# Rebalancing DVE work in the first stage: order of pool tiles against scaling and Strassen sums, ACT/DVE split in the pool projection, and a DMA transpose for one more token tile

A Trainium2 kernel in raw Bass for eight cores, reviewed for correctness before it was run.

## The reference

~~~python
import jax, jax.numpy as jnp
from jax import lax
import numpy as np
D_MODEL = 2048
BATCH = 2
SEQ = 4096
DEPTH = 1
CHUNK = 64
SGU_BLOCK = 128
D_SGU = D_MODEL // 2
SGU_HEADS = 8
SGU_HEAD_DIM = D_SGU // SGU_HEADS
D_POOL = D_MODEL // 2
POOL_WINDOWS = (2, 4, 8, 16)
POOL_GROUPS = len(POOL_WINDOWS)
POOL_GROUP_DIM = D_POOL // POOL_GROUPS
D_FF = -(-8 * D_MODEL // (3 * 256)) * 256
D_IN = 2 * D_SGU + D_POOL + 2 * D_MODEL
EPS = 1e-6
kernel_name = "hybrid_sgu_pool_gated_block"
def rms_norm(x, g):
    xf = x.astype(jnp.float32)
    y = xf * lax.rsqrt(jnp.mean(xf * xf, axis=-1, keepdims=True) + EPS)
    return (y * g.astype(jnp.float32)).astype(x.dtype)
def layer_norm(x, g, b):
    xf = x.astype(jnp.float32)
    mu = jnp.mean(xf, axis=-1, keepdims=True)
    xc = xf - mu
    y = xc * lax.rsqrt(jnp.mean(xc * xc, axis=-1, keepdims=True) + EPS)
    return (y * g.astype(jnp.float32) + b.astype(jnp.float32)).astype(x.dtype)
def sgu_mixer(u, v, ln_g, ln_b, w_s, b_s):
    bsz, s, _ = v.shape
    nb = s // SGU_BLOCK
    v = layer_norm(v, ln_g, ln_b)
    idx = jnp.arange(SGU_BLOCK)
    mask = (idx[:, None] // CHUNK) >= (idx[None, :] // CHUNK)
    w = jnp.where(mask[None], w_s, 0)
    vb = v.reshape(bsz, nb, SGU_BLOCK, SGU_HEADS, SGU_HEAD_DIM)
    mixed = jnp.einsum('hij,bnjhd->bnihd', w, vb) + b_s.T[None, None, :, :, None]
    return u * mixed.reshape(bsz, s, D_SGU)
def pool_mixer(p, w_pool, scale):
    bsz, s, _ = p.shape
    pf = p.astype(jnp.float32)
    c = jnp.cumsum(pf, axis=1)
    count = jnp.arange(1, s + 1, dtype=jnp.float32)
    means = []
    for gi, w in enumerate(POOL_WINDOWS):
        cg = c[..., gi * POOL_GROUP_DIM:(gi + 1) * POOL_GROUP_DIM]
        lag = jnp.pad(cg[:, :s - w], ((0, 0), (w, 0), (0, 0)))
        means.append((cg - lag) / jnp.minimum(count, w)[None, :, None])
    pooled = (jnp.concatenate(means, axis=-1) - pf).astype(p.dtype)
    pooled = pooled.reshape(bsz, s, POOL_GROUPS, POOL_GROUP_DIM)
    y = jnp.einsum('bsgc,gcd->bsgd', pooled, w_pool).reshape(bsz, s, D_POOL)
    return y * scale
def setup_inputs(seed: int = 0) -> dict:
    key = jax.random.key(seed)
    ks = jax.random.split(key, 20)
    f32 = jnp.float32
    def nrm(k, shape, fan_in):
        return jax.random.normal(k, shape, f32) * (fan_in ** -0.5)
    def gain(k, shape):
        return 1.0 + 0.02 * jax.random.normal(k, shape, f32)
    L = DEPTH
    return {
        "x": jax.random.normal(ks[0], (BATCH, SEQ, D_MODEL), f32),
        "norm1_pre": gain(ks[1], (L, D_MODEL)),
        "w_in": nrm(ks[2], (L, D_MODEL, D_IN), D_MODEL),
        "v_ln_g": gain(ks[3], (L, D_SGU)),
        "v_ln_b": 0.02 * jax.random.normal(ks[4], (L, D_SGU), f32),
        "sgu_w": nrm(ks[5], (L, SGU_HEADS, SGU_BLOCK, SGU_BLOCK), SGU_BLOCK),
        "sgu_b": gain(ks[6], (L, SGU_HEADS, SGU_BLOCK)),
        "pool_w": nrm(ks[7], (L, POOL_GROUPS, POOL_GROUP_DIM, POOL_GROUP_DIM), POOL_GROUP_DIM),
        "pool_scale": gain(ks[8], (L, D_POOL)),
        "w_a_out": nrm(ks[9], (L, D_SGU, D_MODEL), D_SGU),
        "w_b_out": nrm(ks[10], (L, D_POOL, D_MODEL), D_POOL),
        "w_mix_out": nrm(ks[11], (L, D_MODEL, D_MODEL), D_MODEL),
        "norm1_post": gain(ks[12], (L, D_MODEL)),
        "norm2_pre": gain(ks[13], (L, D_MODEL)),
        "w_ffn_gate": nrm(ks[14], (L, D_MODEL, D_FF), D_MODEL),
        "w_ffn_up": nrm(ks[15], (L, D_MODEL, D_FF), D_MODEL),
        "w_ffn_down": nrm(ks[16], (L, D_FF, D_MODEL), D_FF),
        "norm2_post": gain(ks[17], (L, D_MODEL)),
    }
def reference(x, norm1_pre, w_in, v_ln_g, v_ln_b, sgu_w, sgu_b, pool_w, pool_scale,
              w_a_out, w_b_out, w_mix_out, norm1_post, norm2_pre, w_ffn_gate,
              w_ffn_up, w_ffn_down, norm2_post):
    s1 = D_SGU
    s2 = 2 * D_SGU
    s3 = s2 + D_POOL
    s4 = s3 + D_MODEL
    for l in range(DEPTH):
        h = rms_norm(x, norm1_pre[l])
        z = jnp.einsum('bsd,de->bse', h, w_in[l])
        uv = jax.nn.gelu(z[..., :s2], approximate=False)
        u, v = uv[..., :s1], uv[..., s1:]
        p = z[..., s2:s3]
        gate_a = jax.nn.sigmoid(z[..., s3:s4])
        gate_b = jax.nn.sigmoid(z[..., s4:])
        y_a = sgu_mixer(u, v, v_ln_g[l], v_ln_b[l], sgu_w[l], sgu_b[l])
        y_b = pool_mixer(p, pool_w[l], pool_scale[l])
        merged = (gate_a * jnp.einsum('bsc,cd->bsd', y_a, w_a_out[l])
                  + gate_b * jnp.einsum('bsc,cd->bsd', y_b, w_b_out[l]))
        mix_out = jnp.einsum('bsd,de->bse', merged, w_mix_out[l])
        x = x + rms_norm(mix_out, norm1_post[l])
        h = rms_norm(x, norm2_pre[l])
        hid = (jax.nn.silu(jnp.einsum('bsd,df->bsf', h, w_ffn_gate[l]))
               * jnp.einsum('bsd,df->bsf', h, w_ffn_up[l]))
        ffn_out = jnp.einsum('bsf,fd->bsd', hid, w_ffn_down[l])
        x = x + rms_norm(ffn_out, norm2_post[l])
    return x
~~~

## The kernel before

This version passed the check below.

Parts that the change does not touch are left out, as marked.

~~~python
import contextlib
import numpy as np
import ml_dtypes
import concourse.bass as bass
import concourse.mybir as mybir
from concourse.bass_utils import run_bass_kernel_spmd
F32 = mybir.dt.float32
BF16 = mybir.dt.bfloat16
U8 = mybir.dt.uint8
AF = mybir.ActivationFunctionType
ALU = mybir.AluOpType
ESZ = {F32: 4, BF16: 2, U8: 1}
D = 2048
DS = 1024
DFF = 5632
NFC = DFF // 128
EPS = 1e-6
NCORES = 8
TOK = 1024
HT = 512
HALO = 16
ARENA_BYTES = 212736
GRAN = 256
# ... lines 24 to 34 left out
class Sched:
# ... lines 36 to 38 left out
    def res(self, x):
# ... lines 40 to 58 left out
        if sp == "sb" and fine and lo >= fine[0] and hi <= fine[1]:
            return [("st", i) for i in range(lo // 4, (hi - 1) // 4 + 1)]
        if dims and dims[-1][0] == 1:
            run = dims[-1][1]
            outer = dims[:-1]
        else:
            run, outer = 1, dims
        nruns = 1
        for st, cnt in outer:
            nruns *= cnt
        if outer and nruns <= 512 and all(st >= 0 for st, _ in outer):
            out = set()
            offs = [0]
# ... lines 72 to 79 left out
    def add(self, eng, fn, reads=(), writes=(), dma=False, group=None, after=()):
        R, W = [], []
# ... lines 82 to 86 left out
        if dma:
            op.key = group if group is not None else ("k", eng) + tuple(W[0])
        op.after = list(after)
        op.idx = len(self.ops)
        self.ops.append(op)
        return op
    def analyze(self):
        last_w, readers = {}, {}
        for i, op in enumerate(self.ops):
# ... lines 96 to 119 left out
            for d, kinds in deps.items():
                if d == i:
                    continue
                dop = self.ops[d]
                if dop.dma and op.dma and dop.group is not None and dop.group == op.group:
                    need = False
                elif dop.dma or op.dma:
                    need = True
                elif dop.eng == op.eng:
                    need = op.eng != "pe" and bool(kinds - {"PSRAR"})
                else:
                    need = True
                if need:
                    op.deps.append(d)
                    dop.signal = True
    def emit(self, sems_ctx):
# ... lines 136 to 152 left out
        for op in self.ops:
            if op.dma and op.group is not None:
                op.sigval = group_total[op.sem]
        semh = {}
# ... lines 157 to 162 left out
        def run(engname, e):
            waited = {}
            for op in per_eng.get(engname, []):
# ... lines 166 to 177 left out
                if op.signal:
                    ins.then_inc(semh[op.sem], 16 if op.dma else 1)
        return run
K = 1024
def build_program():
    nc = bass.Bass("TRN2", target_bir_lowering=False)
    def din(name, shape, dt=F32):
        return nc.dram_tensor(name, list(shape), dt, kind="ExternalInput").ap()
# ... lines 186 to 205 left out
    out_d = nc.dram_tensor("out", [TOK, D], F32, kind="ExternalOutput").ap()
    x1_d = [nc.dram_tensor(f"x1_{t}", [128, D], F32, kind="Internal").ap() for t in range(8)]
    with contextlib.ExitStack() as es:
        arena_t = es.enter_context(nc.sbuf_tensor("arena", [128, ARENA_BYTES], U8))
        psum_t = es.enter_context(nc.psum_tensor("psum", [128, 8, 512], F32))
        S = Sched(nc)
        def at(off, nbytes, dtype, pattern=None, **kw):
            off, nbytes = int(off), int(nbytes)
            assert 0 <= off and off + nbytes <= ARENA_BYTES, (off, nbytes)
            v = arena_t[:, off:off + nbytes].bitcast(dtype)
            return v.rearrange(pattern, **kw) if pattern else v
        class Region:
            def __init__(self, lo, hi):
# ... lines 219 to 229 left out
        bank_seq = list(range(8))
        def nb():
            b = bank_seq[bank_ctr[0]]
            bank_ctr[0] = (bank_ctr[0] + 1) % 8
# ... lines 234 to 276 left out
        wmix = [at(o * K, 16 * K, BF16, "p (k n) -> p k n", k=16) for o in (34, 50, 66, 82)]
        gsums = [at((98 + 8 * i) * K, 8 * K, BF16, "p (k n) -> p k n", k=8) for i in range(3)]
        rawB = [at((170.5 + 8 * i) * K, 8 * K, BF16, "p (f h m) -> p f h m", f=2, h=2) for i in range(2)]
        wab = [at(o * K, 4 * K, BF16, "p (k n) -> p k n", k=16) for o in (122, 126)]
        gp1 = at(190.5 * K, 8 * K, F32)
        hq = [[hT[:, 8 * a:8 * a + 8, HT * b:HT * b + HT] for b in range(2)] for a in range(2)]
        h2q = [[at((98 + 16 * kh + 8 * th) * K, 8 * K, BF16, "p (k n) -> p k n", k=8) for th in range(2)]
               for kh in range(2)]
        hid = [at(o * K, 44 * K, BF16, "p (t f n) -> p t f n", t=4, f=NFC) for o in (34, 130)]
        clw = [at((2 + 8 * i) * K, 8 * K, BF16, "p (k n) -> p k n", k=32) for i in range(2)]
# ... lines 287 to 295 left out
        def stage_A():
            L = HALO + TOK
            XS = 4352
# ... lines 299 to 306 left out
            R = Region(170.5 * K, 199 * K)
# ... lines 308 to 315 left out
            R = Region(206.5 * K, 207.5 * K)
# ... lines 317 to 325 left out
            for kc in range(16):
                dma("pool", wA[kc], w_pA[kc], after=[loads[kc - 6]] if kc >= 6 else [])
            for i in range(4):
                dma("pool", ringA[i], w_pB[i], after=[loads[13 if i == 0 else 14]])
            for ct in range(2):
                dma("pool", Wv[:, ct], w_v[ct], after=[loads[15]])
# ... lines 332 to 349 left out
            slot_of = {4: 0, 5: 1, 6: 2, 7: 3, 0: 4, 1: 5, 2: 6, 3: 7}
            def pool_tile(c):
                g = c // 2
                w = 2 << g
# ... lines 354 to 373 left out
                S.add("dve", lambda e, cur=cur: e.scalar_tensor_tensor(
                    out=pooledT[:, c, :], in0=cur[:, HALO:], scalar=1.0 / w, in1=p_[:, HALO:],
                    op0=ALU.mult, op1=ALU.subtract),
                    reads=[cur, p_], writes=[pooledT[:, c, :]])
                S.add("dve", lambda e, cur=cur: e.tensor_tensor(
                    out=t16, in0=cur[:, HALO:2 * HALO], in1=invf[:, g, :], op=ALU.mult),
                    reads=[cur, invf], writes=[t16])
                S.add("dve", lambda e: e.tensor_tensor(
                    out=pooledT[:, c, 0:HALO], in0=t16, in1=p_[:, HALO:2 * HALO], op=ALU.subtract),
                    reads=[t16, p_], writes=[pooledT[:, c, 0:HALO]])
            banks4 = {c: (nb(), nb()) for c in (4, 5, 6, 7)}
            for kc in range(16):
                x_ = xs[kc]
                g_ = g1T[:, kc:kc + 1]
                sq_ = acc if kc == 0 else sq[kc % 2]
                S.add("dve", lambda e, kc=kc, x_=x_, g_=g_: e.tensor_scalar(
                    out=hT[:, kc, :], in0=x_[:, HALO:], scalar1=g_, scalar2=None, op0=ALU.mult),
# ... lines 391 to 410 left out
            for j, c in enumerate((4, 5, 6, 7)):
                if j == 1:
                    bh = nb()
                    for jj in range(4):
                        fn = halo_mm(bh, jj, lambda kc, jj=jj: wA[kc][:, jj * 128:(jj + 1) * 128])
                        S.add("pe", fn, reads=wA + [hTh], writes=[PS(bh)])
                for hf in range(2):
                    dstp = pj[slot_of[c]][:, HALO + hf * HT: HALO + (hf + 1) * HT]
                    if j < 2 and hf == 1:
                        S.add("dve", lambda e, b1=banks4[c][hf], d=dstp: e.tensor_copy(out=d, in_=PS(b1)),
                              reads=[PS(banks4[c][hf])], writes=[dstp])
                    else:
                        S.add("act", lambda e, b1=banks4[c][hf], d=dstp: e.activation(out=d, in_=PS(b1), func=AF.Copy),
                              reads=[PS(banks4[c][hf])], writes=[dstp])
            def p_half(c, hf):
                slot = ringA[c]
                b1 = nb()
                def mmp(e):
                    ins = None
# ... lines 430 to 435 left out
            def p_halo(c):
                slot = ringA[c]
                b2 = nb()
                S.add("pe", halo_mm(b2, 0, lambda kc: slot[:, kc, :]), reads=[slot, hTh], writes=[PS(b2)])
                return b2
            b00 = p_half(0, 0)
            bcol = nb()
            def mmcol(e):
                ins = None
                for t in range(9):
                    lo, n = (0, HALO) if t == 8 else (HALO + t * 128, 128)
                    ins = e.matmul(PS(bcol)[0:n, t:t + 1], lhsT=acc[:, lo:lo + n], rhs=ones[:, 0:1],
                                   start=True, stop=True)
# ... lines 449 to 460 left out
            for t in range(9):
                n = HALO if t == 8 else 128
                S.add("dve", lambda e, t=t, n=n: e.tensor_scalar(
                    out=diag[t][0:n, 0:n], in0=identf[0:n, 0:n], scalar1=rcol[0:n, t:t + 1], scalar2=None,
# ... lines 465 to 470 left out
            for c in (1, 2):
                halves[c, 0] = p_half(c, 0)
            bb = [nb(), nb(), nb()]
            def mmbc(e):
                ins = None
# ... lines 476 to 484 left out
                S.add("act", lambda e: e.activation(out=d_, in_=PS(b), func=AF.Copy), reads=[PS(b)], writes=[d_])
            for c in range(3):
                half_out(c, 0)
            for i in range(2):
                S.add("act", lambda e, i=i: e.activation(out=rstd_bc[:, i * 512:(i + 1) * 512], in_=PS(bb[i]),
                                                         func=AF.Copy),
                      reads=[PS(bb[i])], writes=[rstd_bc[:, i * 512:(i + 1) * 512]])
            S.add("act", lambda e: e.activation(out=rsh, in_=PS(bb[2])[:, 0:HALO], func=AF.Copy),
                  reads=[PS(bb[2])], writes=[rsh])
            def scale_half(hf):
                r_ = rstd_bc[:, hf * HT:(hf + 1) * HT]
                for k in range(0, 16, 4):
                    h_ = hT[:, k:k + 4, hf * HT:(hf + 1) * HT]
                    S.add("dve", lambda e, h_=h_: e.tensor_tensor(
                        out=h_, in0=h_, in1=r_.rearrange("p (o n) -> p o n", o=1).to_broadcast([128, 4, HT]),
                        op=ALU.mult), reads=[h_, r_], writes=[h_])
            halves[3, 0] = p_half(3, 0)
            half_out(3, 0)
            scale_half(0)
            pool_tile(4)
            for c in range(4):
                halves[c, 1] = p_half(c, 1)
                b = p_halo(c)
                half_out(c, 1)
                d_ = pj[slot_of[c]][:, 0:HALO]
                S.add("act", lambda e, b=b, d_=d_: e.activation(out=d_, in_=PS(b)[:, 0:HALO], func=AF.Copy),
                      reads=[PS(b)], writes=[d_])
            scale_half(1)
            pool_tile(5)
            dma("sp", sgub, sgub_d)
            pair = {}
            def v_stats(tb):
                if tb % 2 == 0:
                    pair["mv"], pair["rs"] = st(4), st(2)
                vgj, mv, bst = vg[tb % 4], pair["mv"], st(12)
                for ct in range(2):
                    b = nb()
                    def mmv(e, ct=ct, b=b):
                        ins = None
                        for kc in range(16):
                            ins = e.matmul(PS(b), lhsT=hT[:, kc, tb * 128:(tb + 1) * 128],
                                           rhs=Wv[:, ct, kc, :], start=(kc == 0), stop=(kc == 15))
                        return ins
                    S.add("pe", mmv, reads=[hT[:, :, tb * 128:(tb + 1) * 128], Wv[:, ct]], writes=[PS(b)])
                    dstv = vgj[:, ct * 512:(ct + 1) * 512]
                    S.add("act", lambda e, b=b, d=dstv: e.activation(out=d, in_=PS(b), func=AF.Gelu),
                          reads=[PS(b)], writes=[dstv])
                    S.add("dve", lambda e, d=dstv, o=bst[:, ct * 6:(ct + 1) * 6]: e.bn_stats(out=o, in_=d),
                          reads=[dstv], writes=[bst[:, ct * 6:(ct + 1) * 6]])
                o_ = mv[:, 2 * (tb % 2):2 * (tb % 2) + 2]
                S.add("dve", lambda e: e.bn_aggr(out=o_, in_=bst), reads=[bst], writes=[o_])
            def v_norm(tb, mv, rs):
                S.add("dve", lambda e: e.tensor_scalar(out=rs, in0=mv[:, 1:4:2], scalar1=EPS, scalar2=None, op0=ALU.add),
                      reads=[mv], writes=[rs])
                S.add("act", lambda e: e.activation(out=rs, in_=rs, func=AF.Sqrt), reads=[rs], writes=[rs])
                S.add("dve", lambda e: e.reciprocal(out=rs, in_=rs), reads=[rs], writes=[rs])
                for t in (tb, tb + 1):
                    S.add("dve", lambda e, t=t: e.tensor_scalar(
                        out=v_ln[:, t, :], in0=vg[t % 4], scalar1=mv[:, 2 * (t - tb):2 * (t - tb) + 1],
                        scalar2=rs[:, t - tb:t - tb + 1], op0=ALU.subtract, op1=ALU.mult),
                        reads=[vg[t % 4], mv, rs], writes=[v_ln[:, t, :]])
            prev = None
            for tb in range(8):
                v_stats(tb)
                if tb % 2 == 0 and prev is not None:
                    v_norm(*prev)
                if tb in (2, 4, 6):
                    pool_tile({2: 6, 4: 7, 6: 0}[tb])
                if tb % 2 == 1:
                    prev = (tb - 1, pair["mv"], pair["rs"])
                if tb == 3:
                    S.add("dve", lambda e: e.memset(sgwT[64:128, :, 0:64], 0.0), reads=[], writes=[sgwT])
                if tb == 5:
                    rb_ = [nb(), nb()]
                    for i in range(2):
                        S.add("pe", lambda e, i=i: e.matmul(PS(rb_[i]), lhsT=onesb, rhs=sgwT[:, 4 * i:4 * i + 4, :],
                                                            start=True, stop=True),
                              reads=[onesb, sgwT], writes=[PS(rb_[i])])
                    for h in range(8):
                        c_ = sgub[:, h, :]
                        S.add("dve", lambda e, h=h, c_=c_: e.scalar_tensor_tensor(
                            out=c_, in0=PS(rb_[h // 4])[:, (h % 4) * 128:(h % 4 + 1) * 128], scalar=lnbT[:, h:h + 1],
                            in1=c_, op0=ALU.mult, op1=ALU.add),
                            reads=[PS(rb_[h // 4]), lnbT, c_], writes=[c_])
            v_norm(*prev)
            def u_mm(h, hf, slot):
                b1 = nb()
                def mmu(e):
                    ins = None
# ... lines 574 to 580 left out
            def u_mix(h, hf):
                b2 = nb()
                def mmx(e):
                    ins = None
# ... lines 585 to 591 left out
                tj = tmpA[hf]
                S.add("dve", lambda e: e.scalar_tensor_tensor(
                    out=tj.rearrange("p (t i) -> p t i", t=4),
                    in0=PS(b2).rearrange("p (t i) -> p t i", t=4), scalar=lngT[:, h:h + 1],
                    in1=sgub[:, h:h + 1, :].to_broadcast([128, 4, 128]), op0=ALU.mult, op1=ALU.add),
                    reads=[PS(b2), sgub, lngT], writes=[tj])
                ugj = ug[hf]
                dsta = yAT[:, h, hf * HT:(hf + 1) * HT]
                S.add("dve", lambda e: e.tensor_tensor(out=dsta, in0=tj, in1=ugj, op=ALU.mult),
                      reads=[tj, ugj], writes=[dsta])
            steps = [(h, hf) for h in range(8) for hf in range(2)]
            uslots = [wtile(w_u[h]) for h in range(4)]
            for i, (h, hf) in enumerate(steps):
                u_mm(h, hf, uslots[h])
                if hf == 1 and h < 4:
                    uslots.append(wtile(w_u[h + 4]))
                if i:
                    u_mix(*steps[i - 1])
                if i in (1, 4, 7):
                    pool_tile((i + 2) // 3)
                if i in (9, 11, 13):
                    hsum(gsums[(i - 9) // 2], *((hq[0][0], hq[1][1], ALU.add), (hq[0][1], hq[1][1], ALU.subtract),
                                                (hq[1][0], hq[0][0], ALU.subtract))[(i - 9) // 2], 0, 512)
                if i == 8:
                    for q in range(2):
                        S.add("pool", lambda e, q=q: e.dma_start(out=rawB[q], in_=w_gg[0, q]),
                              reads=[w_gg], writes=[rawB[q]], dma=True)
            u_mix(*steps[-1])
        def pool_proj():
            for m in range(8):
                g = m // 2
                for hf in range(2):
                    b = nb()
                    def mmb(e, m=m, g=g, b=b, hf=hf):
                        ins = None
                        for kc in range(2):
                            ins = e.matmul(PS(b), lhsT=wpool[:, g, kc, (m % 2) * 128:(m % 2 + 1) * 128],
                                           rhs=pooledT[:, 2 * g + kc, hf * HT:(hf + 1) * HT],
                                           start=(kc == 0), stop=(kc == 1))
                        return ins
                    S.add("pe", mmb, reads=[wpool, pooledT[:, 2 * g:2 * g + 2, hf * HT:(hf + 1) * HT]],
                          writes=[PS(b)])
                    dsty = ybT[:, m, hf * HT:(hf + 1) * HT]
                    if hf:
                        S.add("dve", lambda e, m=m, b=b, d=dsty: e.tensor_scalar(
                            out=d, in0=PS(b), scalar1=pscT[:, m:m + 1], scalar2=None, op0=ALU.mult),
                            reads=[PS(b), pscT], writes=[dsty])
                    else:
                        S.add("act", lambda e, m=m, b=b, d=dsty: e.activation(out=d, in_=PS(b), func=AF.Copy,
                                                                            scale=pscT[:, m:m + 1]),
                              reads=[PS(b), pscT], writes=[dsty])
        held = []
        last_use = {b: -1 for b in range(8)}
        tick = [0]
        def balloc():
            b = min((x for x in range(8) if x not in held), key=lambda x: last_use[x])
            held.append(b)
            return b
        def bfree(b):
            held.remove(b)
            tick[0] += 1
            last_use[b] = tick[0]
# ... lines 654 to 656 left out
        def add2(out, ps, other, op):
            S.add("dve", lambda e: e.tensor_tensor(out=out, in0=ps, in1=other, op=op),
                  reads=[ps, other], writes=[out])
        def hsum(out, a_, b_, op, c0, c1):
            o, x_, y_ = out[:, :, c0:c1], a_[:, :, c0:c1], b_[:, :, c0:c1]
            return S.add("dve", lambda e: e.tensor_tensor(out=o, in0=x_, in1=y_, op=op),
                         reads=[x_, y_], writes=[o])
        class Scheme:
            def __init__(self, n, raw, ws, quads, sums, tset, load, outp):
                self.n, self.raw, self.ws, self.tset, self.load, self.outp = n, raw, ws, tset, load, outp
                (h11, h12), (h21, h22) = quads
                self.x = {1: sums[0], 2: h11, 3: sums[1], 4: sums[2], 5: h22, 6: h12, 7: h21}
                self.held = {}
                self.gate = {}
            def wsums(self, j, part, which=(0, 1)):
# ... lines 672 to 676 left out
                jobs = (((s52, r[:, :, 0], r[:, :, 1], ALU.add), (s1, a11, a22, ALU.add)),
                        ((s6, a21, a11, ALU.subtract), (s7, a12, a22, ALU.subtract)))[part]
                for o, x_, y_, op in [jobs[i] for i in which]:
                    op_ = S.add("pool" if part else "dve",
                                lambda e, o=o, x_=x_, y_=y_, op=op: e.tensor_tensor(out=o, in0=x_, in1=y_, op=op),
                                reads=[x_, y_], writes=[o], after=self.gate.get(j, ()) if part else ())
                    if not part:
                        self.gate[j] = [op_]
# ... lines 685 to 704 left out
            def run(self, j, sums=True):
# ... lines 706 to 709 left out
                b3 = self.prod(j, 3)
                add2(t2, PS(b3), s2, ALU.subtract)
                if sums:
                    self.wsums(j + 1, 0)
                self.copy_out(s5, self.prod(j, 5))
                b1 = self.prod(j, 1)
                add2(t1, PS(b1), s5, ALU.subtract)
                add2(t2, PS(b1), t2, ALU.add)
                bfree(b1)
                add2(s5, PS(b3), s5, ALU.add)
                bfree(b3)
                self.outp(j, 1, 0, 1)
                b4 = self.held[j] if early else self.prod(j, 4)
                self.load(j + len(self.raw))
                add2(t1, PS(b4), t1, ALU.add)
# ... lines 725 to 736 left out
            def run_one_set(self, j, mid=None, ahead=True):
# ... lines 738 to 742 left out
                b3 = self.prod(j, 3)
                add2(t2, PS(b3), s2, ALU.subtract)
                b4 = self.prod(j, 4)
                self.load(j + len(self.raw))
                add2(t1, PS(b4), s5, ALU.subtract)
                add2(s2, PS(b4), s2, ALU.add)
                bfree(b4)
# ... lines 750 to 769 left out
        def stage_B():
            (h11, h12), (h21, h22) = hq
            o = 186.5 * K
            ws = [(at(o, 4 * K, BF16, "p (f m) -> p f m", f=2), at(o + 4 * K, 2 * K, BF16),
# ... lines 774 to 780 left out
            def sigm(q, i, src):
                o = tmp[q][i]
                S.add("act", lambda e: e.activation(out=o, in_=src, func=AF.Sigmoid), reads=[src], writes=[o])
            scheme = Scheme(16, rawB, ws, hq, gsums, lambda j: tmp[j % 2], load,
                            lambda j, i, f_, hf: sigm(j % 2, i, tmp[j % 2][i]))
            def wab_slot(d):
# ... lines 787 to 790 left out
            def y_part(p):
                t_ = tmp
                for n_, i in enumerate((0, 1, 3, 2) if p < 7 else (1, 0, 2, 3)):
                    f_, hf = place[i]
                    d = 2 * p + f_
# ... lines 796 to 800 left out
                            for kc in range(8):
                                ins = e.matmul(PS(b), lhsT=wab_slot(d)[:, 8 * q + kc, :], rhs=src[:, kc, tk],
                                               start=(kc == 0), stop=(kc == 7))
                            return ins
                        S.add("pe", mmy, reads=[wab_slot(d), src[:, :, tk]], writes=[PS(b)])
                        add2(t_[q][i], PS(b), t_[q][i], ALU.mult)
                        bfree(b)
                    a_, b_ = (t_[q][i].rearrange("p (t n) -> p t n", t=4) for q in range(2))
                    dstm = mergedT[:, hf * 4:(hf + 1) * 4, d, :]
                    S.add("dve", lambda e, a_=a_, b_=b_, dd=dstm: e.tensor_tensor(out=dd, in0=a_, in1=b_, op=ALU.add),
                          reads=[a_, b_], writes=[dstm])
                    if n_ >= 2:
                        wab_load(d + 2)
            scheme.wsums(0, 0)
            scheme.wsums(0, 1)
            wab_load(0)
            wab_load(1)
            pool_proj()
            for i in range(8):
                last_use[bank_seq[(bank_ctr[0] + i) % 8]] = i - 8
            dma("pool", wmix[0], w_mix[0])
            def early():
                scheme.wsums(1, 0, [0])
                hsum(h12, h11, h12, ALU.add, 0, 512)
                hsum(h21, h21, h22, ALU.add, 0, 512)
            for p in range(8):
                scheme.run_one_set(2 * p, early if p == 0 else None, p > 0)
                scheme.run_one_set(2 * p + 1)
                if p == 7:
                    dma("sp", gp1, gp1_d)
                    dma("pool", wmix[2], w_mix[2])
                    dma("pool", wmix[3], w_mix[3])
                y_part(p)
                if p < 4:
                    k_ = slice(4 * p, 4 * p + 4)
                    dma("pool", wmix[1][:, k_, :], w_mix[1][:, k_, :])
            oldest_first()
        def stage_CD():
# ... lines 839 to 841 left out
            sg = [at((69 + 2 * i) * K, 2 * K, F32) for i in range(2)]
            items = [dict(tb=t, xs=xr[t % 3], xb=xnb[t % 2], mo=mo[t % 3], parts=st(4),
                          ssq=st(1), rs=st(1), ssq2=st(1), rs2=st(1)) for t in range(8)]
            def x_load(t):
# ... lines 846 to 854 left out
            def c_mix(it, ets=range(4)):
                t = it["tb"]
                for et in ets:
                    b = nb()
                    def mmc(e, b=b, et=et):
                        ins = None
# ... lines 861 to 873 left out
            def c_chain(it):
                t = it["tb"]
                S.add("dve", lambda e: e.tensor_reduce(out=it["ssq"], in_=it["parts"],
                                                       axis=mybir.AxisListType.X, op=ALU.add),
                      reads=[it["parts"]], writes=[it["ssq"]])
                rstd_ops(it["ssq"], it["rs"], 128)
                S.add("dve", lambda e: e.scalar_tensor_tensor(out=it["xs"], in0=it["mo"], scalar=it["rs"],
                                                              in1=it["xs"], op0=ALU.mult, op1=ALU.add),
                      reads=[it["mo"], it["rs"], it["xs"]], writes=[it["xs"]])
                S.add("act", lambda e: e.activation(out=it["xb"], in_=it["xs"], func=AF.Square,
                                                    accum_out=it["ssq2"]),
                      reads=[it["xs"]], writes=[it["xb"], it["ssq2"]])
                dma("sp", x1_d[t], it["xs"])
                rstd_ops(it["ssq2"], it["rs2"], 128)
                for i in range(2):
                    c_ = slice(i * 1024, (i + 1) * 1024)
                    S.add("dve", lambda e, i=i, c_=c_: e.scalar_tensor_tensor(
                        out=it["xb"][:, c_], in0=it["xs"][:, c_], scalar=it["rs2"], in1=g2r[i],
                        op0=ALU.mult, op1=ALU.mult),
                        reads=[it["xs"][:, c_], it["rs2"], g2r[i]], writes=[it["xb"][:, c_]])
                for kh in range(2 if t < 6 else 0):
                    dstT = h2q[kh][t // 4][:, :, (t % 4) * 128:(t % 4 + 1) * 128]
                    src = it["xb"][:, kh * 1024:(kh + 1) * 1024]
                    S.add("sp", lambda e, d=dstT, s_=src: e.dma_start(out=d, in_=s_, transpose=True),
                          reads=[src], writes=[dstT], dma=True)
                x_load(t + 3)
            def turn(t, bank):
                for kh in range(2):
                    b = bank()
                    xb_ = items[t]["xb"][:, kh * 1024:(kh + 1) * 1024]
                    def tr(e, b=b, xb_=xb_):
                        ins = None
                        for c in range(8):
                            ins = e.transpose(out=PSB(b)[:, c * 128:(c + 1) * 128],
                                              in_=xb_[:, c * 128:(c + 1) * 128], identity=ident)
                        return ins
                    S.add("pe", tr, reads=[xb_, ident], writes=[PS(b)])
                    d_ = h2q[kh][1][:, :, (t - 4) * 128:(t - 3) * 128]
                    s_ = PSB(b).rearrange("p (k n) -> p k n", k=8)
                    if kh and t < 7:
                        S.add("dve", lambda e, d_=d_, s_=s_: e.tensor_copy(out=d_, in_=s_), reads=[PS(b)], writes=[d_])
                    else:
                        S.add("act", lambda e, d_=d_, s_=s_: e.activation(out=d_, in_=s_, func=AF.Copy),
                              reads=[PS(b)], writes=[d_])
                    if bank is balloc:
                        bfree(b)
            NP = (NFC - 2) // 2
            NM = 2 * NP
# ... lines 922 to 929 left out
            def d_classic(i, hf):
# ... lines 931 to 946 left out
                bfree(b2)
            h11, h12, h21, h22 = h2q[0][0], h2q[0][1], h2q[1][0], h2q[1][1]
            tmp = [[at((2 + 8 * q + 2 * i) * K, 2 * K, F32) for i in range(4)] for q in range(2)]
            def tset(j):
                return [at((73 + 2 * j) * K, 2 * K, F32)] + tmp[j][1:] if j < 2 else tmp[j % 2]
            def outp(j, i, f_, hf):
                q = j % 2
                if q == 0:
                    o = tset(j)[i]
                    S.add("act", lambda e: e.activation(out=o, in_=o, func=AF.Silu), reads=[o], writes=[o])
                else:
                    product(hid[hf][:, :, 2 * (j // 2) + f_, :], tset(j - 1)[i], tset(j)[i])
            scheme = Scheme(NM, raw, [(wS52[q], wS1[q], wS6[q], wS7[q]) for q in range(2)], h2q, hs, tset, raw_load, outp)
            for et in range(3):
                c_mix(items[0], [et])
                c_mix(items[1], [et])
            for t in range(8):
                c_mix(items[t], range(4) if t > 1 else [3])
                if t in (3, 5):
                    S.add("pool", lambda e, t=t: e.dma_start(
                        out=clw[t // 2 - 1].rearrange("p (a k) n -> p a (k n)", a=4),
                        in_=w_gc[t // 2 - 1].rearrange("a p n -> p a n")),
                          reads=[w_gc], writes=[clw[t // 2 - 1]], dma=True)
                if t == 7:
                    raw_load(0)
                if t == 7:
                    turn(6, nb)
                c_chain(items[t])
            raw_load(1)
            scheme.wsums(0, 0)
            hsum(hs[2], h21, h11, ALU.subtract, 0, 512)
            scheme.wsums(1, 0)
            d_classic(0, 0)
            hsum(hs[0], h11, h22, ALU.add, 0, 384)
            hsum(hs[1], h12, h22, ALU.subtract, 0, 384)
            d_classic(1, 0)
            turn(7, balloc)
            scheme.start(0)
            scheme.start(1)
            hsum(hs[1], h12, h22, ALU.subtract, 384, 512)
            scheme.gate[0] = [hsum(hs[0], h11, h22, ALU.add, 384, 512)]
            d_classic(0, 1)
            d_classic(1, 1)
            hsum(h12, h11, h12, ALU.add, 0, 512)
            scheme.gate[1] = [hsum(h21, h21, h22, ALU.add, 0, 512)]
            scheme.wsums(0, 1)
            raw_load(2)
# ... lines 994 to 1001 left out
        def stage_E():
            fo = [at((174 + 6 * t) * K if t < 4 else (98 + 6 * (t - 4)) * K, 6 * K, F32) for t in range(8)]
            gp2 = at(122 * K, 8 * K, F32)
            f3 = [at((14 + 2 * i) * K, 2 * K, F32) for i in range(2)]
            junk = at(206 * K, K, BF16)
            x1 = [at(198 * K, 8 * K, F32)]
            x1 += [at((34 + 11 * t) * K if t < 4 else (130 + 11 * (t - 4)) * K, 8 * K, F32) for t in range(7)]
            parts = [st(4) for _ in range(7)] + [st(5)]
            dma("sp", gp2, gp2_d)
            dma("sp", x1[0], x1_d[0])
            def e_pass(et, tbs, release):
                banks = {t: nb() for t in tbs}
                for fg in range(11):
                    slot = dn_ring[(et * 11 + fg) % 12]
# ... lines 1016 to 1027 left out
                for t in tbs:
                    b = banks[t]
                    g_ = gp2[:, et * 512:(et + 1) * 512]
                    part = parts[t][:, et:et + 1]
                    dst = fo[t][:, et * 512:(et + 1) * 512] if et < 3 else f3[t % 2]
                    S.add("act", lambda e, b=b, p=part: e.activation(out=junk, in_=PS(b), func=AF.Square,
                                                                     accum_out=p),
# ... lines 1035 to 1049 left out
            def e_last():
                t = 7
                halves = [nb(), nb()]
                for hc, b in enumerate(halves):
                    lo = 256 * hc
# ... lines 1055 to 1081 left out
                for q in range(4):
                    s_ = f3[1] if q == 3 else fo[t][:, q * 512:(q + 1) * 512]
                    x_ = x1[t][:, q * 512:(q + 1) * 512]
                    S.add("dve", lambda e, s_=s_, x_=x_: e.scalar_tensor_tensor(
                        out=x_, in0=s_, scalar=rs, in1=x_, op0=ALU.mult, op1=ALU.add),
                        reads=[s_, rs, x_], writes=[x_])
                    S.add("act" if q % 2 else "sp", lambda e, x_=x_, q=q: e.dma_start(
                        out=out_d[t * 128:(t + 1) * 128, q * 512:(q + 1) * 512], in_=x_),
                        reads=[x_], writes=[("dram", "out", t, q)], dma=True)
# ... lines 1091 to 1107 left out
        for i, op in enumerate(S.ops):
            if op.dma and any(w[:2] == ("dram", "out") for w in op.W) and i not in fin.deps:
                fin.deps.append(i)
        run = S.emit(lambda name: es.enter_context(nc.semaphore("s" + name)))
# ... lines 1112 to 1128 left out
def _tile_cols(W, ncol):
    K, N = W.shape
    return np.ascontiguousarray(W.reshape(K // 128, 128, N // ncol, ncol).transpose(2, 1, 0, 3))
def prepare_inputs(x, norm1_pre, w_in, v_ln_g, v_ln_b, sgu_w, sgu_b, pool_w, pool_scale,
# ... lines 1133 to 1180 left out
    S = x.shape[1]
    cores_per_b = S // TOK
    for c in range(NCORES):
# ... lines 1184 to 1191 left out
        m["xT"] = np.ascontiguousarray(xe.T.reshape(16, 128, HALO + TOK))
        iv = inv_first if q == 0 else inv_std
        m["tab"] = tab.copy()
        m["tab"][:, 64:128] = iv.reshape(1, 64)
        in_maps.append(m)
    return in_maps
_CACHE = {}
def kernel(**inputs):
# ... lines 1200 to 1205 left out
    B, S, _ = x.shape
# ... lines 1207 to 1213 left out
~~~

## The change

The change shortens the stretches where the tensor engine waits on DVE. Pool tiles 4 and 5 are issued ahead of the `scale_half` passes, and the remaining pool tiles are spread over the v and u loops. The sum for `gsums[0]` moves behind `pool_proj`, where ACT now evacuates three quarters of the banks. Token tile 6 of the second norm goes through the SP DMA transpose like tiles 0 to 5, so only tile 7 still uses PE transposes.

~~~diff
--- before.py
+++ after.py
@@ -499,19 +499,19 @@
                         out=h_, in0=h_, in1=r_.rearrange("p (o n) -> p o n", o=1).to_broadcast([128, 4, HT]),
                         op=ALU.mult), reads=[h_, r_], writes=[h_])
             halves[3, 0] = p_half(3, 0)
             half_out(3, 0)
+            pool_tile(4)
             scale_half(0)
-            pool_tile(4)
             for c in range(4):
                 halves[c, 1] = p_half(c, 1)
                 b = p_halo(c)
                 half_out(c, 1)
                 d_ = pj[slot_of[c]][:, 0:HALO]
                 S.add("act", lambda e, b=b, d_=d_: e.activation(out=d_, in_=PS(b)[:, 0:HALO], func=AF.Copy),
                       reads=[PS(b)], writes=[d_])
+            pool_tile(5)
             scale_half(1)
-            pool_tile(5)
             dma("sp", sgub, sgub_d)
             pair = {}
             def v_stats(tb):
                 if tb % 2 == 0:
@@ -547,10 +547,10 @@
             for tb in range(8):
                 v_stats(tb)
                 if tb % 2 == 0 and prev is not None:
                     v_norm(*prev)
-                if tb in (2, 4, 6):
-                    pool_tile({2: 6, 4: 7, 6: 0}[tb])
+                if tb in (2, 4):
+                    pool_tile(5 + tb // 2)
                 if tb % 2 == 1:
                     prev = (tb - 1, pair["mv"], pair["rs"])
                 if tb == 3:
                     S.add("dve", lambda e: e.memset(sgwT[64:128, :, 0:64], 0.0), reads=[], writes=[sgwT])
@@ -606,13 +606,14 @@
                 if hf == 1 and h < 4:
                     uslots.append(wtile(w_u[h + 4]))
                 if i:
                     u_mix(*steps[i - 1])
-                if i in (1, 4, 7):
-                    pool_tile((i + 2) // 3)
-                if i in (9, 11, 13):
-                    hsum(gsums[(i - 9) // 2], *((hq[0][0], hq[1][1], ALU.add), (hq[0][1], hq[1][1], ALU.subtract),
-                                                (hq[1][0], hq[0][0], ALU.subtract))[(i - 9) // 2], 0, 512)
+                if i in (1, 3, 5, 8):
+                    pool_tile(i // 2)
+                if i == 11:
+                    hsum(gsums[1], hq[0][1], hq[1][1], ALU.subtract, 0, 512)
+                if i == 13:
+                    hsum(gsums[2], hq[1][0], hq[0][0], ALU.subtract, 0, 512)
                 if i == 8:
                     for q in range(2):
                         S.add("pool", lambda e, q=q: e.dma_start(out=rawB[q], in_=w_gg[0, q]),
                               reads=[w_gg], writes=[rawB[q]], dma=True)
@@ -631,9 +632,9 @@
                         return ins
                     S.add("pe", mmb, reads=[wpool, pooledT[:, 2 * g:2 * g + 2, hf * HT:(hf + 1) * HT]],
                           writes=[PS(b)])
                     dsty = ybT[:, m, hf * HT:(hf + 1) * HT]
-                    if hf:
+                    if hf and m % 2:
                         S.add("dve", lambda e, m=m, b=b, d=dsty: e.tensor_scalar(
                             out=d, in0=PS(b), scalar1=pscT[:, m:m + 1], scalar2=None, op0=ALU.mult),
                             reads=[PS(b), pscT], writes=[dsty])
                     else:
@@ -815,8 +816,9 @@
             scheme.wsums(0, 1)
             wab_load(0)
             wab_load(1)
             pool_proj()
+            hsum(gsums[0], h11, h22, ALU.add, 0, 512)
             for i in range(8):
                 last_use[bank_seq[(bank_ctr[0] + i) % 8]] = i - 8
             dma("pool", wmix[0], w_mix[0])
             def early():
@@ -890,9 +892,9 @@
                     S.add("dve", lambda e, i=i, c_=c_: e.scalar_tensor_tensor(
                         out=it["xb"][:, c_], in0=it["xs"][:, c_], scalar=it["rs2"], in1=g2r[i],
                         op0=ALU.mult, op1=ALU.mult),
                         reads=[it["xs"][:, c_], it["rs2"], g2r[i]], writes=[it["xb"][:, c_]])
-                for kh in range(2 if t < 6 else 0):
+                for kh in range(2 if t < 7 else 0):
                     dstT = h2q[kh][t // 4][:, :, (t % 4) * 128:(t % 4 + 1) * 128]
                     src = it["xb"][:, kh * 1024:(kh + 1) * 1024]
                     S.add("sp", lambda e, d=dstT, s_=src: e.dma_start(out=d, in_=s_, transpose=True),
                           reads=[src], writes=[dstT], dma=True)
@@ -968,10 +970,8 @@
                         in_=w_gc[t // 2 - 1].rearrange("a p n -> p a n")),
                           reads=[w_gc], writes=[clw[t // 2 - 1]], dma=True)
                 if t == 7:
                     raw_load(0)
-                if t == 7:
-                    turn(6, nb)
                 c_chain(items[t])
             raw_load(1)
             scheme.wsums(0, 0)
             hsum(hs[2], h21, h11, ALU.subtract, 0, 512)
~~~

## The check

The check is the build for the chip, then a run in the instruction-level simulator with its race detector on. The run must end, and the outputs must be finite and agree with the reference within bounds. The ways it can end:

A. it passes
B. a data race: two accesses to the same memory (SBUF, PSUM or DRAM) that nothing orders, a PSUM bank conflict among them
C. a semaphore race: a wait that different increments can meet, or an increment or clear that is not ordered with a wait and can change what the wait sees
D. deadlock or hang: instructions wait on each other for ever, whether the build finds the cycle, the simulator stops, or the run times out
E. NaN or inf turns up in an output or on the way
F. wrong values: finite, but they differ from the reference by more than the check allows
G. a read of memory that was never written or still holds another tile's data, or an access out of bounds
H. the build refuses the kernel: no space, an operand or instruction that the hardware rules do not allow, or a check of the builder such as low-precision accumulation
I. the chip stops the program with an error

## The review, before the run

**Pool tile coverage (least trust).** `pool_proj` reads every `pooledT[:, 2*g + kc, ...]`, so `pool_tile(c)` must run once for each c in 0..7.

- Before the change: 4 and 5 ran in the p phase, 6, 7 and 0 at tb = 2, 4, 6, and `(i + 2) // 3` gave 1, 2, 3 at i = 1, 4, 7. All eight ran.
- After the change: 4 and 5 run in the p phase, and `5 + tb // 2` gives 6 and 7 at tb = 2, 4. The u loop has `if i in (1, 3, 5, 8): pool_tile(i // 2)`, where 1, 3, 5, 8 give 0, 1, 2 and **4**.

Tile 3 is therefore never computed, and tile 4 is computed twice. No other visible line writes `pooledT[:, 3, :]`.

**Consequence of the missing tile.** Group 1 (m = 2, 3) contracts over `pooledT[:, 2:4, :]`. Half of its contraction is whatever those arena bytes held before.
- The pooled values for window 4 have a standard deviation near 0.87. Losing half the inputs of 256 of the 1024 `ybT` rows gives the b branch a relative error near 0.35.
- With the a branch of similar size, `mix_out` is off by roughly a quarter. `norm1_post` rescales rows but does not remove this, and the FFN then works on the wrong rows. An output error of ten percent or more is far above bf16 noise.

**Consequence of the second tile 4.** `pj[slot_of[4]]` is read again late. If the hidden lines scale `p_` in place, `rstd` is applied twice, and if the slot has been reused, tile 4 is garbage as well.

**Finite or NaN.** The address of `pooledT` is not shown.
- `wmix[0]` is loaded into 34–50 K directly after `pool_proj`, which suggests `pooledT` is there, over stage A bf16 weights that are dead by then. Stale bf16 weights are finite.
- If it lies over the fp32 `xs` instead, low halves read as bf16 would include NaN patterns. Never-written bytes would be NaN in the simulator.

Finite wrong values look likeliest.

**Races and deadlock.** `S.analyze` derives dependencies from declared reads and writes in program order. The second `pool_tile(4)` is ordered against the `pj` slot and `pooledT`. The projection's matmul still depends on the last writer of the stale bytes, so nothing races. All waits point to earlier ops and the DMA groups are not touched, so no cycle appears.

**`pool_tile` before `scale_half`.** `scale_half` writes `hT`; the visible pool ops read `cur`, `p_`, `t16` and `invf`, not `hT`. `rstd_bc` and `rsh` are written before either. Safe.

**`gsums[0]`.** It is now `h11 + h22` after `pool_proj`. Of the `hq` quadrants `early()` changes only h12 and h21, and the product using `x[1]` runs later in `run_one_set(0, ...)`. `gsums[1]` and `gsums[2]` keep their operands and still precede `early()`. Safe.

**`pool_proj` split.** Odd m with hf = 1 goes to DVE and the rest to ACT, each with the same `pscT` scale. Every bank is evacuated once. Safe.

**DMA transpose for t = 6.** The destination `h2q[kh][1][:, :, 256:384]` equals the slice that `turn(6, nb)` wrote. The source `xnb[0]` is a declared read, and `hsum(..., 0, 384)` waits through its declared read of h22. All visible transposes are on SP, so the Trainium skill's DMA page rule against two transposing streams in flight is kept. Its two keys may cost up to two more semaphores; a build limit is possible but unlikely.

**PSUM banks.** Dropping `turn(6, nb)` removes two `nb()` calls. This only shifts the bank rotation, and dependencies are per bank.

Chances: A 2, B 2, C 1, D 1, E 20, F 64, G 7, H 2, I 1.

Forecast: F.

## The result

The version read memory that it had not written, or went out of bounds.

~~~text
RuntimeError: Attempt to read data for sbuf tensor arena (id: 6) accessed memory that's uninitialized
~~~

## The repair

A later version passed the same check. Against the failing version:

~~~diff
--- before.py
+++ after.py
@@ -601,19 +601,19 @@
                       reads=[tj, ugj], writes=[dsta])
             steps = [(h, hf) for h in range(8) for hf in range(2)]
             uslots = [wtile(w_u[h]) for h in range(4)]
             for i, (h, hf) in enumerate(steps):
                 u_mm(h, hf, uslots[h])
                 if hf == 1 and h < 4:
                     uslots.append(wtile(w_u[h + 4]))
                 if i:
                     u_mix(*steps[i - 1])
-                if i in (1, 3, 5, 8):
+                if i in (1, 3, 5, 7):
                     pool_tile(i // 2)
                 if i == 11:
                     hsum(gsums[1], hq[0][1], hq[1][1], ALU.subtract, 0, 512)
                 if i == 13:
                     hsum(gsums[2], hq[1][0], hq[0][0], ALU.subtract, 0, 512)
                 if i == 8:
                     for q in range(2):
                         S.add("pool", lambda e, q=q: e.dma_start(out=rawB[q], in_=w_gg[0, q]),
                               reads=[w_gg], writes=[rawB[q]], dma=True)
~~~

## Why

**The fault.** The u loop of stage A now holds `if i in (1, 3, 5, 8):` followed by `pool_tile(i // 2)`. Integer division gives 0, 1, 2 and 4 for these four trips. `pool_tile(4)` and `pool_tile(5)` already ran in the p phase, and `pool_tile(5 + tb // 2)` gives 6 and 7 at tb = 2 and 4. The set is therefore 4, 5, 6, 7, 0, 1, 2, 4: tile 4 twice and tile 3 never. The old code gave 1, 2, 3 at i = 1, 4, 7 and took tile 0 at tb = 6, so all eight ran.

**From the missing tile to the message.** `pool_tile(c)` fills `pooledT[:, c, :]`, and no other printed line writes that view. `pool_proj` reads `pooledT[:, 2 * g + kc, hf * HT:(hf + 1) * HT]`. With m = 0 and 1, g is 0 and the reads touch chunks 0 and 1, which were written. With m = 2, g is 1, and kc = 1 gives 2 * 1 + 1 = 3. The first matmul to read chunk 3 is m = 2, hf = 0, kc = 1. Its input had no producer, and the tool reports a read of the `arena` tensor that "accessed memory that's uninitialized".

The printed lines allocate a single SBUF tensor, `arena`, and `at` cuts the views from it, so the message names only `arena`. The message gives no offset and no instruction. That it came from this matmul is an inference from the code.

`Sched` derives dependencies from declared reads and writes. A read without an earlier writer gives it no edge to add, and in the printed lines it raises no complaint, so the kernel builds and the fault appears only in the run.

**The repair.** The tuple becomes `(1, 3, 5, 7)`. Now `i // 2` gives 0, 1, 2, 3, so every tile runs once. This restores the missing producer, which is a cure. It also removes the second `pool_tile(4)`; that is the same edit, so the run does not separate the two effects. The second call repeats work on `pj[slot_of[4]]`, written earlier in stage A, which makes it a poor candidate for a never-written read, though part of `pool_tile` is left out.

**What has nothing to do with it.** The repair leaves every other hunk as it was, among them the order of `pool_tile` and `scale_half`, the later `hsum(gsums[0], ...)`, `if hf and m % 2:`, and the DMA transpose of token tile 6 in place of `turn(6, nb)`. The repaired version passed, so none of these fails the check.

**What the evidence does not settle.** The address of `pooledT` is not printed. The message implies that the bytes read had never been written, but not where they lie. What values the program would have produced if the read had been allowed is not shown.

## On a chip

The harm would be real, by the code: the matmuls for m = 2 and 3 would contract half their inputs over whatever SBUF held at chunk 3, so the b branch and everything after it would be wrong or NaN. No chip run is shown, and nothing shown says that the chip would report such a read.

## The review in hindsight

The review named the cause and chose another letter. Its enumeration, "where 1, 3, 5, 8 give 0, 1, 2 and **4**", with the conclusion that tile 3 is never computed, is exactly the fault.

The step that went wrong is the guess about the bytes: "which suggests `pooledT` is there, over stage A bf16 weights that are dead by then." The support was a list of regions in use elsewhere and the load of `wmix[0]` after `pool_proj`. That position is also consistent with the load replacing some other dead buffer, so it does not place `pooledT`, and even the right place would not show that every byte there had been written before. The run speaks against the bytes being written, not against the place. The address lies in left-out lines and could not be read off.

A second slip was independent of the address. The review wrote "Never-written bytes would be NaN in the simulator" and let that weigh for E. A view with no producer that lands on fresh bytes is a read of never-written memory, and here the simulator stopped the read itself. With the location unknown, G deserved far more than 7 against F's 64.

The remaining hunks were judged correctly: the repaired version keeps them all and passes.

## What to carry to other kernels

When calls that each fill one slice are rescheduled over loop trips through an index formula, write out every trip and its argument, and compare the resulting list with the slices the consumer reads. Changing one trip number can also change the formula's result: with 8 in place of 7, `i // 2` is 4 and not 3. In a kernel that cuts its buffers from one arena, a consumer without a producer can still build, as here, and the error may name only the arena, so count producers per slice by reading. If the buffer's address is unknown, do not assume that a missing producer leaves finite stale data there.
